# A change to a kernel

A Trainium2 kernel in Tile. Each change is traced through the code before it is run; then its result is given, and at the end why.

## The inputs

From the reference program:

~~~python
D_MODEL = 1024
BATCH = 1
SEQ = 256
DEPTH = 2
GRID_W = 64
CTX_LEN = 256
N_MIXERS = 2
N_HEADS = 16
N_KV_HEADS = 4
HEAD_DIM = D_MODEL // N_HEADS
GROUP = N_HEADS // N_KV_HEADS
Q_DIM = N_HEADS * HEAD_DIM
KV_DIM = N_KV_HEADS * HEAD_DIM
WINDOW = 128
BLOCK = 128
ROPE_THETA = 10000.0
ROPE_QUARTER = HEAD_DIM // 4
CONV_WIDTH = 3
D_FF = 2816
N_MOD = 9
RMS_EPS = 1e-6
NEG_INF = -1e30
HALF_STEP = 0.5
kernel_name = 'hybrid_shortconv_swa_macaron_dit'
_drawn_inputs = setup_inputs
def setup_inputs(seed: int = 0) -> dict:
    key = jax.random.key(seed)
    ks = jax.random.split(key, 16)
    n_conv = (DEPTH + 1) // N_MIXERS
    n_attn = DEPTH // N_MIXERS
    def w(k, shape, fan_in, gain=1.0):
        return gain * fan_in ** -0.5 * jax.random.normal(k, shape, jnp.float32)
    return {
        'x': jax.random.normal(ks[0], (BATCH, SEQ, D_MODEL), jnp.float32),
        'c': jax.random.normal(ks[1], (BATCH, D_MODEL), jnp.float32),
        'ctx': jax.random.normal(ks[2], (BATCH, CTX_LEN, D_MODEL), jnp.float32),
        'c_ctx': jax.random.normal(ks[3], (D_MODEL,), jnp.float32),
        'w_mod': w(ks[4], (DEPTH, D_MODEL, N_MOD * D_MODEL), D_MODEL, 0.5),
        'b_mod': 0.02 * jax.random.normal(ks[5], (DEPTH, N_MOD * D_MODEL), jnp.float32),
        'norm_g': 1.0 + 0.05 * jax.random.normal(ks[6], (DEPTH, 6, D_MODEL), jnp.float32),
        'ffn_w_gu': w(ks[7], (DEPTH, 2, D_MODEL, 2 * D_FF), D_MODEL),
        'ffn_w_down': w(ks[8], (DEPTH, 2, D_FF, D_MODEL), D_FF),
        'conv_w_in': w(ks[9], (n_conv, D_MODEL, 3 * D_MODEL), D_MODEL),
        'conv_w': w(ks[10], (n_conv, CONV_WIDTH, D_MODEL), CONV_WIDTH),
        'conv_w_out': w(ks[11], (n_conv, D_MODEL, D_MODEL), D_MODEL),
        'attn_w_qkv': w(ks[12], (n_attn, D_MODEL, Q_DIM + 2 * KV_DIM), D_MODEL),
        'attn_w_o': w(ks[13], (n_attn, Q_DIM, D_MODEL), Q_DIM),
        'attn_sink': 0.5 * jax.random.normal(ks[14], (n_attn, N_HEADS), jnp.float32),
    }
def setup_inputs(seed=0):
    import zlib
    import numpy as np
    out = dict(_drawn_inputs(seed))
    spreads = {}
    factors = {'attn_sink': 8.0}
    for name, (base, spread) in spreads.items():
        noise = np.random.default_rng([zlib.crc32(name.encode()), seed]).standard_normal(out[name].shape)
        drawn = base * np.exp(spread * noise) if base else spread * noise
        out[name] = __import__('jax').numpy.asarray(drawn.astype(out[name].dtype))
    for name, factor in factors.items():
        out[name] = (out[name] * factor).astype(out[name].dtype)
    return out
~~~

## The kernel

This version passes the check below.

~~~python
from contextlib import ExitStack
import numpy as np
import concourse.bass as bass
import concourse.bacc as bacc
import concourse.tile as tile
from concourse import mybir
from concourse.bass_utils import run_bass_kernel_spmd
from concourse.masks import make_identity
F32 = mybir.dt.float32
F32R = mybir.dt.float32r
BF16 = mybir.dt.bfloat16
AF = mybir.ActivationFunctionType
ALU = mybir.AluOpType
AX = mybir.AxisListType
P = 128
D = 1024
KT = D // P
S = 256
N = 2 * S
DFF = 2816
FT = DFF // P
CHUNKS = ((0, 8), (8, 15), (15, 22))
HQ, HKV, HD = 16, 4, 64
GRID_W = 64
EPS = 1e-6
SLOT = 8
RING = 8
RAW = 3
HEAD = 4
AT = (2.3, 3.6, 14.5, 15.7)
X = slice(0, S)
Z = slice(S, N)
ALL = slice(0, N)
MODS = [(0, 1, 1), (0, 0, 1), (0, 2, 1), (0, 4, 1), (0, 3, 1), (0, 5, 1), (0, 7, 1), (0, 6, 1), (0, 8, 1),
        (1, 1, 1), (1, 0, 1), (1, 2, 1), (1, 4, 1), (1, 3, 1), (1, 5, 0), (1, 7, 0), (1, 6, 0), (1, 8, 0)]
def q_perm():
    heads = []
    for t in range(8):
        p, j = divmod(t, 4)
        heads += [8 * p + j, 8 * p + 4 + j]
    return np.concatenate([np.arange(h * HD, (h + 1) * HD) for h in heads])
def tiles_of(w):
    k, m = w.shape
    return w.reshape(k // P, P, m // P, P).transpose(2, 0, 1, 3)
def slots_of(seq):
    n = seq.shape[0]
    return seq.reshape(n // SLOT, SLOT, P, P).transpose(0, 2, 1, 3).reshape(n // SLOT, P, SLOT * P)
def ffn_slots(w_gu, w_down):
    gu = tiles_of(w_gu)
    dn = tiles_of(w_down)
    out = []
    for a, b in CHUNKS:
        out.append(slots_of(np.stack([gu[a:b], gu[FT + a:FT + b]], 1).reshape(-1, P, P)))
        out.append(slots_of(dn[:, a:b].reshape(-1, P, P)))
    return out
def lay_out(i):
    f = np.float32
    w = []
    w += ffn_slots(i["ffn_w_gu"][0, 0], i["ffn_w_down"][0, 0])
    ci = tiles_of(i["conv_w_in"][0]).reshape(3, 8, KT, P, P)
    w.append(slots_of(ci[[1, 2, 0]].transpose(1, 0, 2, 3, 4).reshape(-1, P, P)))
    w.append(slots_of(tiles_of(i["conv_w_out"][0]).reshape(-1, P, P)))
    w += ffn_slots(i["ffn_w_gu"][0, 1], i["ffn_w_down"][0, 1])
    w += ffn_slots(i["ffn_w_gu"][1, 0], i["ffn_w_down"][1, 0])
    qkv = i["attn_w_qkv"][0]
    pm = q_perm()
    w.append(slots_of(tiles_of(np.concatenate([qkv[:, pm], qkv[:, D:D + 256]], 1)).reshape(-1, P, P)))
    v = qkv[:, D + 256:].reshape(2, 4, P, 256).transpose(0, 2, 1, 3).reshape(2, P, 1024)
    w.append(v)
    w.append(slots_of(tiles_of(i["attn_w_o"][0][pm]).reshape(-1, P, P)))
    w += ffn_slots(i["ffn_w_gu"][1, 1], i["ffn_w_down"][1, 1])
    wst = np.concatenate(w, 0)
    wm = i["w_mod"].reshape(2, D, 9, D).transpose(0, 2, 3, 1)
    wm = np.stack([wm[l, c] for l, c, _ in MODS]).reshape(len(MODS), KT, P, D)
    wm[0] = wm[0].reshape(D, D).T.reshape(KT, P, D)
    bm = i["b_mod"].reshape(2, 9, KT, P)
    bm = np.stack([bm[l, c] for l, c, _ in MODS]).transpose(2, 0, 1)
    ng = i["norm_g"].reshape(12, KT, P).transpose(2, 0, 1)
    cw = i["conv_w"][0].reshape(3, KT, P).transpose(2, 0, 1)
    xz = np.concatenate([i["x"][0], i["ctx"][0]], 0).reshape(N, KT, P).transpose(2, 1, 0)
    d = np.arange(HD)
    axis, half, quar = d // 32, (d // 16) % 2, d % 16
    tok = np.arange(S)
    inv = f(10000.0) ** (-(np.arange(16, dtype=f)) / f(16))
    pos = np.stack([(tok // GRID_W).astype(f), (tok % GRID_W).astype(f)])
    ang = pos[axis] * inv[quar][:, None]
    cos = np.tile(np.cos(ang), (2, 1)).astype(f)
    sin = np.tile(np.sin(ang), (2, 1)).astype(f)
    rot = np.zeros((P, P), f)
    for o in range(P):
        if half[o % HD] == 0:
            rot[o + 16, o] = -1.0
        else:
            rot[o - 16, o] = 1.0
    a = np.arange(P)
    m0 = np.where(a[None, :] <= a[:, None], 0.0, -1e30).astype(f)
    m1 = np.where(a[:, None] <= a[None, :], 0.0, -1e30).astype(f)
    cst = np.concatenate([cos, sin, cos * f(HD ** -0.5), sin * f(HD ** -0.5), rot, m0, m1], 1)
    cc = np.stack([i["c"].reshape(D), i["c_ctx"].reshape(D)])
    cp = cc.reshape(2, KT, P).transpose(2, 1, 0)
    vec = np.concatenate([cp.reshape(P, -1), bm.reshape(P, -1), ng.reshape(P, -1), cw.reshape(P, -1)], 1)
    arrays = dict(xz=xz, wst=wst, wmd=wm.reshape(-1, P, D), vec=vec, cst=cst, cc=cc.reshape(1, 2 * D),
                  snk=i["attn_sink"].reshape(1, HQ))
    return {k: np.ascontiguousarray(a) for k, a in arrays.items()}
class Kernel:
    def __init__(self, ctx, tc, a):
        self.tc, self.nc, self.a = tc, tc.nc, a
        nc = self.nc
        ent = ctx.enter_context
        self.cp = ent(tc.tile_pool(name="cp", bufs=1))
        self.ring = ent(tc.tile_pool(name="ring", bufs=RING))
        self.wk = ent(tc.tile_pool(name="wk", bufs=2))
        self.ps = ent(tc.tile_pool(name="ps", bufs=4, space=bass.MemoryType.PSUM))
        self.st = ent(tc.tile_pool(name="st", bufs=2, space=bass.MemoryType.PSUM))
        self.ut = ent(tc.tile_pool(name="ut", bufs=2, space=bass.MemoryType.PSUM))
        self.slot_at = 0
        self.slots = {}
        self.mod_at = 0
        self.mods = {}
        self.mod_due = None
        self.all_raw = 1 << 30
        cp = self.cp
        crow = []
        for v in range(2):
            t = self.ring.tile([1, D], F32, name="crow", tag="wmd", bufs=2)
            nc.sync.dma_start(out=t, in_=a["cc"][:, v * D:(v + 1) * D])
            crow.append(t)
        nvec = a["vec"].shape[1]
        self.vec = cp.tile([P, nvec], F32, name="vec")
        nc.sync.dma_start(out=self.vec, in_=a["vec"])
        n0 = 2 * KT
        nb = n0 + len(MODS) * KT
        self.bm = lambda m: self.vec[:, n0 + m * KT:n0 + (m + 1) * KT]
        self.g = lambda l, j: self.vec[:, nb + (6 * l + j) * KT:nb + (6 * l + j + 1) * KT]
        self.cw = lambda j, m: self.vec[:, nb + 96 + j * KT + m:nb + 96 + j * KT + m + 1]
        self.xra = cp.tile([P, KT, N], F32, name="xr")
        self.xr = [self.xra[:, k] for k in range(KT)]
        nc.sync.dma_start(out=self.xra[:, :, X], in_=a["xz"][:, :, X])
        self.ones = cp.tile([P, P], F32, name="ones")
        nc.gpsimd.memset(self.ones, 1.0)
        self.mean = cp.tile([P, 1], F32, name="mean")
        nc.gpsimd.memset(self.mean, 1.0 / D)
        self.mhalf = cp.tile([P, 2], F32, name="mhalf")
        nc.gpsimd.memset(self.mhalf, -0.5)
        self.ident = cp.tile([P, P], F32, name="ident")
        make_identity(nc, self.ident)
        self.sp = cp.tile([P, KT, 2], F32, name="sp")
        nc.scalar.activation(self.sp.rearrange("p k v -> p (k v)"), self.vec[:, 0:n0], AF.Silu)
        self.sc = [cp.tile([P, D], F32, name=f"sc{v}", tag=f"sc{v}") for v in range(2)]
        self.crow = crow
    def silu_rows(self, v):
        nc = self.nc
        for q in range(2):
            b = self.bank()
            nc.tensor.matmul(b, self.ones[0:1, :], self.crow[v][:, q * 512:(q + 1) * 512], start=True, stop=True)
            nc.scalar.activation(self.sc[v][:, q * 512:(q + 1) * 512], b, AF.Silu)
    def load(self):
        nc, s = self.nc, self.slot_at
        spare = s >= self.all_raw and s % 5 > 2
        self.slot_at += 1
        raw = self.ring.tile([P, SLOT * P], F32, name="raw", **(dict(tag="wmd", bufs=2) if spare else dict(tag="raw", bufs=RAW)))
        sub = nc.gpsimd if s < 4 else nc.vector
        nc.sync.dma_start(out=raw, in_=self.a["wst"][s])
        hi = self.ring.tile([P, SLOT * P], F32R, name="whi", tag="whi")
        lo = self.ring.tile([P, SLOT * P], F32R, name="wlo", tag="wlo")
        nc.scalar.activation(hi, raw, AF.Copy)
        sub.tensor_tensor(lo, raw, hi.bitcast(F32), ALU.subtract)
        return hi, lo
    def wtile(self, base, i):
        s, j = divmod(i, SLOT)
        s += base
        if s not in self.slots:
            assert s == self.slot_at, (s, self.slot_at)
            self.slots = {q: v for q, v in self.slots.items() if q > s - 12}
            self.slots[s] = self.load()
        hi, lo = self.slots[s]
        return hi[:, j * P:(j + 1) * P], lo[:, j * P:(j + 1) * P]
    def mod_fetch(self):
        m, j = divmod(self.mod_at, KT)
        self.mod_at += 1
        wt = self.ring.tile([P, D], F32, name="wmd", tag="wmd", bufs=2)
        self.nc.sync.dma_start(out=wt, in_=self.a["wmd"][m * KT + j])
        self.mod_due = (m, j, wt)
    def mod_step(self, last=False):
        nc = self.nc
        due = self.mod_due
        self.mod_due = None
        if not last:
            self.mod_fetch()
        if due is None:
            return
        m, j, wt = due
        l, c, both = MODS[m]
        if j == 0:
            self.mods[l, c] = [self.cp.tile([P, KT], F32, name=f"mod{l}_{c}_{v}") for v in range(1 + both)]
        for v in range(1 + both):
            self.dot(wt, v, self.bm(m)[:, j:j + 1], self.mods[l, c][v][:, j:j + 1])
        if j == KT - 1:
            for v in range(1 + both):
                t = self.mods[l, c][v]
                if c % 3 == 1:
                    nc.vector.scalar_tensor_tensor(t, t, 1.0, self.g(l, c // 3 * 2), ALU.add, ALU.mult)
                elif c % 3 == 2:
                    nc.vector.scalar_tensor_tensor(t, t, 1.0 if c == 5 else 0.5, self.g(l, c // 3 * 2 + 1),
                                                   ALU.mult, ALU.mult)
    def dot(self, wt, v, b, out):
        junk = self.wk.tile([P, D], BF16, name="junk", tag="junk", bufs=1)
        self.keep(self.nc.vector.tensor_tensor_reduce(junk, wt, self.sc[v], 1.0, b, ALU.mult, ALU.add, out))
    def keep(self, inst):
        self.tc.stamp_issue_order_token(inst.ins, "kept")
    def mods_until(self, n):
        while self.mod_at < n * KT:
            self.mod_step()
        if self.mod_due is not None:
            self.mod_step(True)
    def rms_of(self, parts):
        nc = self.nc
        prb = self.st.tile([P, 512], F32, name="prb", tag="st")
        pst = prb[:, S:S + 2]
        last = len(parts) - 1
        for t in range(2):
            for i, q in enumerate(parts):
                nc.tensor.matmul(pst[:, t:t + 1], q[:, t * P:(t + 1) * P], self.mean, start=i == 0, stop=i == last)
        ms = self.wk.tile([P, 2], F32, name="ms", tag="ms")
        nc.vector.tensor_scalar(ms, pst, EPS, None, ALU.add)
        r = self.wk.tile([P, 2], F32, name="rr", tag="rr")
        nc.gpsimd.tensor_tensor(r, ms, self.mhalf, ALU.pow)
        return prb, r
    def spread(self, prb, r):
        for t in range(2):
            self.nc.tensor.matmul(prb[:, t * P:(t + 1) * P], r[:, t:t + 1].to_broadcast([P, P]), self.ident,
                                  start=True, stop=True)
        return prb[:, :S]
    def half_bank(self):
        return self.ut.tile([P, 512], F32, name="ut", tag="ut")[:, :S]
    def new_h(self):
        self.h = [(self.cp.tile([P, N], F32R, name=f"hh{k}", tag=f"hh{k}"),
                   self.cp.tile([P, N], F32R, name=f"hl{k}", tag=f"hl{k}")) for k in range(KT)]
    def norms(self, v, y, parts, nxt, fold):
        nc = self.nc
        sl = (X, Z)[v]
        pr = self.rms_of(parts)
        yield
        r = self.spread(*pr)
        rb = r.rearrange("p (a s) -> p a s", a=1).to_broadcast([P, 2, S])
        for k in range(0, KT, 2):
            u = self.ut.tile([P, 512], F32, name="ut", tag="ut").rearrange("p (a s) -> p a s", a=2)
            xk = self.xra[:, k:k + 2, sl]
            nc.vector.tensor_mul(u, y[:, k:k + 2, sl], rb)
            nc.vector.tensor_add(xk, xk, u)
            if nxt is None:
                nc.sync.dma_start(out=self.a["out"][k:k + 2].rearrange("k p s -> p k s"), in_=xk)
                continue
            if k == 0:
                acc = sq = self.wk.tile([P, 2, S], F32, name="acc", tag="junk", bufs=1)
            else:
                sq = self.wk.tile([P, 2, S], F32, name="sq", tag="sq")
            nc.scalar.activation(sq, xk, AF.Square)
            if 0 < k < KT - 2:
                nc.gpsimd.tensor_tensor(acc, acc, sq, ALU.add)
        if nxt is None:
            return
        if fold:
            nc.vector.tensor_add(acc, acc, sq)
            nc.vector.tensor_add(acc[:, 0], acc[:, 0], acc[:, 1])
            parts = [acc[:, 0]]
        else:
            parts = [acc[:, 0], acc[:, 1], sq[:, 0], sq[:, 1]]
        yield
        pr = self.rms_of(parts)
        yield
        l, j = nxt
        a, sh = self.mods[l, 3 * j + 1][v], self.mods[l, 3 * j][v]
        r = self.spread(*pr)
        for k in range(KT):
            t = self.half_bank()
            hi, lo = self.h[k]
            nc.vector.scalar_tensor_tensor(t, self.xr[k][:, sl], a[:, k:k + 1], r, ALU.mult, ALU.mult)
            nc.scalar.activation(hi[:, sl], t, AF.Identity, bias=sh[:, k:k + 1])
            nc.vector.scalar_tensor_tensor(lo[:, sl], t, sh[:, k:k + 1], hi[:, sl].bitcast(F32), ALU.add,
                                           ALU.subtract)
    @staticmethod
    def weave(works, chain=None, at=()):
        at, t = list(at), 0.0
        for w in works:
            for us in w:
                t += us
                while at and t >= at[0]:
                    at.pop(0)
                    next(chain, None)
        for _ in chain or ():
            pass
    def groups(self, jobs, sl, rhs, base):
        nc = self.nc
        n = sl.stop - sl.start
        last = len(rhs) - 1
        for i, (rhi, rlo) in enumerate(rhs):
            for pt, w in jobs:
                whi, wlo = self.wtile(base, w + i)
                nc.tensor.matmul(pt[:, :n], whi, rhi[:, sl], start=i == 0, stop=False)
                nc.tensor.matmul(pt[:, :n], wlo, rhi[:, sl], start=False, stop=False)
                nc.tensor.matmul(pt[:, :n], whi, rlo[:, sl], start=False, stop=i == last)
            yield 3 * len(jobs) * n / 2350
    def bank(self):
        return self.ps.tile([P, 512], F32, name="mm", tag="mm")
    def hilo(self, pair, sl, src, sub=None, keep=False):
        hi, lo = pair
        self.nc.scalar.activation(hi[:, sl], src, AF.Copy)
        i = (sub or self.nc.vector).tensor_tensor(lo[:, sl], src, hi[:, sl].bitcast(F32), ALU.subtract)
        if keep:
            self.keep(i)
    def new_act(self, n):
        return [(self.cp.tile([P, N], F32R, name=f"ah{k}", tag=f"ah{k}"),
                 self.cp.tile([P, N], F32R, name=f"al{k}", tag=f"al{k}")) for k in range(n)]
    def new_y(self):
        return self.cp.tile([P, KT, N], F32, name="y", tag="y")
    def gate_up(self, sl, base, ms, act):
        nc = self.nc
        n = sl.stop - sl.start
        banks = [self.bank() for _ in range(2 * len(ms))]
        tiles = [(2 * m + q) * KT for m in ms for q in range(2)]
        if len(ms) == 1 and sl is ALL:
            for b, w in zip(banks, tiles):
                yield from self.groups([(b, w)], sl, self.h, base)
        else:
            for w in tiles:
                self.wtile(base, w)
            yield from self.groups(list(zip(banks, tiles)), sl, self.h, base)
        for i, m in enumerate(ms):
            pg, pu = banks[2 * i:2 * i + 2]
            sg = self.wk.tile([P, N], F32, name="sg", tag="tmp", bufs=3)
            nc.scalar.activation(sg[:, :n], pg[:, :n], AF.Silu)
            pr = self.wk.tile([P, N], F32, name="pr", tag="tmp", bufs=3)
            self.keep(nc.vector.tensor_mul(pr[:, :n], pu[:, :n], sg[:, :n]))
            self.hilo(act[m], sl, pr[:, :n], keep=True)
    def project(self, sl, base, m, nk, act, y, part, fin=None, fold=True):
        nc = self.nc
        n = sl.stop - sl.start
        p = self.bank()
        assert len(act) == nk
        yield from self.groups([(p, m * nk)], sl, act, base)
        ym = y[:, m, sl]
        if part in ("first", "only"):
            nc.scalar.activation(ym, p[:, :n], AF.Copy)
        else:
            self.keep(nc.vector.tensor_add(ym, ym, p[:, :n]))
        if part in ("last", "only"):
            parts, coef = fin
            if m == 0:
                parts.append(self.wk.tile([P, S], F32, name="accy", tag="accy0" if sl is X else "accy1", bufs=1))
                sq = parts[0]
            else:
                sq = self.wk.tile([P, S], F32, name="sqy", tag="sqy")
            nc.scalar.activation(sq, ym, AF.Square)
            if m == KT - 1 and not fold:
                parts.append(sq)
            elif m > 0:
                nc.gpsimd.tensor_tensor(parts[0], parts[0], sq, ALU.add)
            nc.scalar.activation(ym, ym, AF.Copy, scale=coef[:, m:m + 1])
    def tail(self, l, j, xz, base, nk, act, y, part, nxt):
        coef = self.mods[l, 3 * j + 2]
        parts = [[], []]
        if nxt is not None:
            self.new_h()
        works = [[self.project(sl, base, m, nk, act, y, part, (parts[v], coef[v]), xz) for m in range(KT)]
                 for v, sl in enumerate((X, Z)[:1 + xz])]
        self.weave(works[0])
        x = self.norms(0, y, parts[0], nxt, xz)
        if not xz:
            for _ in x:
                pass
            return None
        self.weave(works[1], x, AT)
        return self.norms(1, y, parts[1], nxt, True)
    def pacer(self, nmods, njobs):
        todo = nmods * KT - self.mod_at
        state = [0, 0]
        def pace(weight=1):
            state[0] += weight
            while state[1] < min(todo, -(-todo * state[0] // njobs)):
                self.mod_step()
                state[1] += 1
        return pace
    def ffn(self, l, j, xz, nxt, nmods, pending):
        first = l == 0 and j == 0
        base = 0 if first else self.slot_at
        y = self.new_y()
        full = ALL if xz else X
        pace = self.pacer(nmods, 2 * (22 - (2 if first else HEAD)) + 16)
        for ci, (a, b) in enumerate(CHUNKS):
            nk = b - a
            act = self.new_act(nk)
            m0 = 0
            if ci == 0:
                if first:
                    m0 = 2
                    self.weave([self.gate_up(ALL, base, range(m0), act)])
                elif xz:
                    m0 = HEAD
                    self.weave([self.gate_up(X, base, [m], act) for m in range(m0)], pending, AT)
                    self.weave([self.gate_up(Z, base, [m], act) for m in range(m0)])
            for m in range(m0, nk):
                self.weave([self.gate_up(full, base, [m], act)])
                pace(2)
            base += 2 * nk
            part = ("first", "mid", "last")[ci]
            if ci < 2:
                for m in range(KT):
                    self.weave([self.project(full, base, m, nk, act, y, part)])
                    pace()
            else:
                self.mods_until(nmods)
                rest = self.tail(l, j, xz, base, nk, act, y, part, nxt)
            base += nk
        return rest
    def conv(self, l, nxt, nmods, pending):
        nc = self.nc
        base = self.slot_at
        act = self.new_act(KT)
        y = self.new_y()
        pace = self.pacer(nmods, KT - 2)
        def mix(sl, m, cg, u, b):
            n = sl.stop - sl.start
            hs = slice(sl.start // S, sl.stop // S)
            nh = n // S
            cs = self.wk.tile([P, N], F32, name="sg", tag="tmp", bufs=3)
            nc.scalar.activation(cs[:, :n], cg[:, :n], AF.Copy)
            cu = self.wk.tile([P, 2, S + 2], F32, name="cu", tag="sq")
            nc.gpsimd.memset(cu[:, hs, 0:1], 0.0)
            nc.gpsimd.memset(cu[:, hs, S + 1:S + 2], 0.0)
            v3 = lambda t: t[:, :n].rearrange("p (h s) -> p h s", h=nh)
            nc.vector.tensor_mul(cu[:, hs, 1:S + 1], v3(u), v3(cs))
            t = self.wk.tile([P, N], F32, name="pr", tag="tmp", bufs=3)
            nc.scalar.activation(v3(t), cu[:, hs, 0:S], AF.Identity, scale=self.cw(0, m))
            nc.vector.scalar_tensor_tensor(v3(t), cu[:, hs, 1:S + 1], self.cw(1, m), v3(t), ALU.mult, ALU.add)
            nc.vector.scalar_tensor_tensor(v3(t), cu[:, hs, 2:S + 2], self.cw(2, m), v3(t), ALU.mult, ALU.add)
            nc.vector.tensor_mul(t[:, :n], b[:, :n], t[:, :n])
            self.hilo(act[m], sl, t[:, :n])
        def channel(sl, m):
            ps = [self.bank() for _ in range(3)]
            jobs = [(p, (3 * m + q) * KT) for q, p in enumerate(ps)]
            if sl is ALL:
                for q in jobs:
                    yield from self.groups([q], sl, self.h, base)
            else:
                for _, w in jobs:
                    self.wtile(base, w)
                yield from self.groups(jobs, sl, self.h, base)
            mix(sl, m, *ps)
        m0 = 2
        self.weave([channel(X, m) for m in range(m0)], pending, AT)
        self.weave([channel(Z, m) for m in range(m0)])
        for m in range(m0, KT):
            self.weave([channel(ALL, m)])
            pace()
        base += 3 * KT
        self.mods_until(nmods)
        return self.tail(l, 1, True, base, KT, act, y, "only", nxt)
    def attention(self, l, nxt, nmods, pending):
        nc, cp, wk = self.nc, self.cp, self.wk
        base = self.slot_at
        act = [(cp.tile([P, N], F32R, name=f"ah{k}", tag=f"ah{k}"),
                cp.tile([P, N], F32R, name=f"al{k}", tag=f"al{k}")) for k in range(KT)]
        rt = self.ring.tile([P, 4, S], F32, name="rtab", tag="raw", bufs=RAW)
        nc.sync.dma_start(out=rt, in_=self.a["cst"][:, :4 * S].rearrange("p (a s) -> p a s", a=4))
        rtab = [rt[:, 0:2], rt[:, 2:4]]
        msk = wk.tile([P, 3 * P], F32, name="msk", tag="junk", bufs=1)
        nc.scalar.dma_start(out=msk, in_=self.a["cst"][:, 4 * S:])
        rot = wk.tile([P, P], F32R, name="rot", tag="tmp", bufs=3)
        nc.scalar.activation(rot, msk[:, 0:P], AF.Copy)
        mib = wk.tile([P, 3 * P], BF16, name="mib", tag="tmp", bufs=3)
        mkb, idb = mib[:, :2 * P], mib[:, 2 * P:]
        nc.vector.tensor_copy(mkb, msk[:, P:])
        nc.vector.tensor_copy(idb, self.ident)
        snk = cp.tile([P, HQ], F32, name="snk")
        nc.scalar.dma_start(out=snk, in_=self.a["snk"].partition_broadcast(P))
        kt = []
        for i in range(2):
            t = cp.tile([P, 2, N], F32R, name="kt", tag=f"sc{i}")
            kt.append((t[:, 0], t[:, 1]))
        def rope(p, pair, tab):
            rh = wk.tile([P, S], F32R, name="rh", tag="sqy")
            rl = wk.tile([P, S], F32R, name="rl", tag="accy0", bufs=1)
            self.hilo((rh, rl), X, p[:, X])
            t1 = wk.tile([P, S], F32, name="t1", tag="sq")
            nc.scalar.activation(t1, p[:, X], AF.Copy)
            nc.gpsimd.tensor_tensor(t1, t1, tab[:, 0], ALU.mult)
            yield
            pr = self.bank()
            nc.tensor.matmul(pr[:, X], rot, rh, start=True, stop=False)
            nc.tensor.matmul(pr[:, X], rot, rl, start=False, stop=True)
            t2 = wk.tile([P, S], F32, name="t2", tag="sq")
            nc.vector.tensor_mul(t2, pr[:, X], tab[:, 1])
            nc.gpsimd.tensor_tensor(t1, t1, t2, ALU.add)
            self.hilo(pair, X, t1)
        self.all_raw = base
        turning = []
        def query(t):
            p = self.bank()
            for i, us in enumerate(self.groups([(p, t * KT)], X, self.h, base)):
                if i == 5 and turning:
                    next(turning.pop(), None)
                yield us
            turning.append(rope(p, act[t], rtab[1]))
            next(turning[0])
        def key(i):
            p = self.bank()
            for q, us in enumerate(self.groups([(p, (8 + i) * KT)], ALL, self.h, base)):
                if q == 3 and turning:
                    next(turning.pop(), None)
                yield us
            turning.append(rope(p, kt[i], rtab[0]))
            next(turning[0])
            self.hilo(kt[i], Z, p[:, Z])
        self.weave([query(t) for t in range(8)], pending, AT)
        self.weave([key(i) for i in range(2)])
        base += 10
        vt = cp.tile([P, 2, 4, HKV, P], F32R, name="vt", tag="y")
        vv = [[vt[:, i, t] for t in range(4)] for i in range(2)]
        nc.gpsimd.memset(vt.bitcast(F32), 0.0)
        vps = [self.bank() for _ in range(4)]
        for s in range(2):
            for t in range(4):
                if s == 0 and t == 1:
                    next(turning.pop(), None)
                for q in range(4):
                    k = 4 * s + q
                    if base + s not in self.slots:
                        self.slots[base + s] = self.load()
                    wh, wl = (w[:, q * S:(q + 1) * S] for w in self.slots[base + s])
                    hh, hl = (h[:, t * P:(t + 1) * P] for h in self.h[k])
                    nc.tensor.matmul(vps[t][:, X], hh, wh, start=k == 0, stop=False)
                    nc.tensor.matmul(vps[t][:, X], hl, wh, start=False, stop=False)
                    nc.tensor.matmul(vps[t][:, X], hh, wl, start=False, stop=k == KT - 1)
        base += 2
        for t in range(4):
            src = vps[t][:, X].rearrange("p (g e d) -> p g e d", e=2, d=HD)
            for e in range(2):
                dh = vv[0][t].rearrange("p (g e) c -> p g e c", e=2)[:, :, e, e * HD:(e + 1) * HD]
                dl = vv[1][t].rearrange("p (g e) c -> p g e c", e=2)[:, :, e, e * HD:(e + 1) * HD]
                nc.scalar.activation(dh, src[:, :, e], AF.Copy)
                nc.vector.tensor_tensor(dl, src[:, :, e], dh.bitcast(F32), ALU.subtract)
        units = [(p2, qb, e) for p2 in range(2) for qb in range(2) for e in range(2)]
        soft, turned, pos = {}, {}, {}
        def scores(i):
            p2, qb, e = units[i]
            g = 2 * p2 + e
            rows = slice(e * HD, (e + 1) * HD)
            m4, s4, n4, es, r4 = (wk.tile([P, 4], F32, name=n, tag=n) for n in ("m4", "s4", "n4", "es", "r4"))
            pe = []
            kh, kl = (w[rows, :] for w in kt[p2])
            for j in range(4):
                qh, ql = (w[rows, qb * P:(qb + 1) * P] for w in act[4 * p2 + j])
                sp = self.bank()
                nc.tensor.matmul(sp, qh, kh, start=True, stop=False)
                nc.tensor.matmul(sp, qh, kl, start=False, stop=False)
                nc.tensor.matmul(sp[:, (1 - qb) * P:(2 - qb) * P], idb, mkb[:, qb * P:(qb + 1) * P], start=False,
                                 stop=False)
                nc.tensor.matmul(sp, ql, kh, start=False, stop=True)
                h = 4 * g + j
                nc.vector.tensor_reduce(m4[:, j:j + 1], sp, AX.X, ALU.max)
                nc.vector.tensor_scalar(n4[:, j:j + 1], m4[:, j:j + 1], snk[:, h:h + 1], -1.0, ALU.max, ALU.mult)
                e_ = cp.tile([P, 512], F32, name="pe", tag=f"hh{(4 * i + j) % 8}")
                nc.scalar.activation(e_, sp, AF.Exp, bias=n4[:, j:j + 1], accum_out=s4[:, j:j + 1])
                pe.append(e_)
            nc.vector.tensor_add(es, snk[:, 4 * g:4 * g + 4], n4)
            nc.scalar.activation(es, es, AF.Exp)
            nc.vector.tensor_add(s4, s4, es)
            nc.vector.reciprocal(r4, s4)
            dg = cp.tile([P, 4, P], F32, name="dg4", tag=f"hl{6 + i % 2}")
            for j in range(4):
                nc.gpsimd.tensor_scalar(dg[:, j], self.ident, r4[:, j:j + 1], None, ALU.mult)
            soft[i] = pe, dg
        def turn(i):
            pe, dg = soft.pop(i)
            turned[i] = []
            for kc in range(4):
                tp = self.ut.tile([P, 512], F32, name="tp", tag="ut")
                for j in range(4):
                    nc.tensor.matmul(tp[:, j * P:(j + 1) * P], pe[j][:, kc * P:(kc + 1) * P], dg[:, j], start=True,
                                     stop=True)
                q = 2 * ((4 * i + kc) % 3)
                th = cp.tile([P, 512], F32R, name="th", tag=f"hl{q}")
                tl = cp.tile([P, 512], F32R, name="tl", tag=f"hl{q + 1}")
                self.hilo((th, tl), ALL, tp)
                turned[i].append((th, tl))
        def values(i):
            p2, qb, e = units[i]
            g = 2 * p2 + e
            if e == 0:
                pos[i // 2] = self.st.tile([P, 512], F32, name="po", tag="st")
            po = pos[i // 2]
            for kc, (th, tl) in enumerate(turned.pop(i)):
                nc.tensor.matmul(po, vv[0][kc][:, g], th, start=e == 0 and kc == 0, stop=False)
                nc.tensor.matmul(po, vv[1][kc][:, g], th, start=False, stop=False)
                nc.tensor.matmul(po, vv[0][kc][:, g], tl, start=False, stop=e == 1 and kc == 3)
            if e == 1:
                for j in range(4):
                    osl = slice(S + qb * P, S + (qb + 1) * P)
                    self.hilo(act[4 * p2 + j], osl, po[:, j * P:(j + 1) * P])
        scores(0)
        for i in range(len(units)):
            if i + 1 < len(units):
                scores(i + 1)
            if i > 0:
                values(i - 1)
            turn(i)
        values(len(units) - 1)
        self.mods_until(nmods)
        y = self.new_y()
        oact = [(hi[:, S:], lo[:, S:]) for hi, lo in act]
        self.tail(l, 1, False, base, KT, oact, y, "only", nxt)
    def start(self):
        nc = self.nc
        xn = self.new_y()
        b1 = self.cp.tile([P, KT, 1], F32, name="b1")
        nc.vector.tensor_scalar(b1[:, :, 0], self.bm(0), 1.0, None, ALU.add)
        sca = self.cp.tile([P, KT, 2], F32, name="sca")
        shi = self.cp.tile([P, KT, 2], F32, name="shi")
        for c, t in ((1, sca), (0, shi)):
            self.mods[0, c] = [t[:, :, v] for v in range(2)]
        self.new_h()
        def fetch(c, k, tag, bufs):
            wt = self.ring.tile([P, D], F32, name="wmd", tag=tag, bufs=bufs)
            nc.sync.dma_start(out=wt, in_=self.a["wmd"][c * KT + k])
            return wt
        scale = [fetch(0, k, "whi", RING) for k in range(KT)]
        shift = [fetch(1, 0, "wlo", RING)]
        nc.sync.dma_start(out=self.xra[:, :, Z], in_=self.a["xz"][:, :, Z])
        shift.append(fetch(1, 1, "wlo", RING))
        for i in range(2):
            shift.append(fetch(1, 2 + i, "wlo", RING))
            for q in range(2):
                self.wtile(0, (2 * i + q) * SLOT)
        for i in range(2):
            shift.append(fetch(1, 4 + i, "wmd", 2))
        for i in range(2):
            shift.append(fetch(1, 6 + i, "raw", RAW))
        def stats(v):
            h = (X, Z)[v]
            sq = [self.cp.tile([P, 2, S], F32, name="sq0", tag=f"a{'hl'[v]}{i}") for i in range(4)]
            for i in range(4):
                nc.scalar.activation(sq[i], self.xra[:, 2 * i:2 * i + 2, h], AF.Square)
            for i, q in ((0, 1), (2, 3), (0, 2)):
                nc.vector.tensor_add(sq[i], sq[i], sq[q])
            pr = self.rms_of([sq[0][:, 0], sq[0][:, 1]])
            yield
            r = self.spread(*pr)
            rb = r.rearrange("p (a s) -> p a s", a=1).to_broadcast([P, 2, S])
            for k in range(0, KT, 2):
                nc.vector.tensor_mul(xn[:, k:k + 2, h], self.xra[:, k:k + 2, h], rb)
            yield
        ps = [self.bank() for _ in range(2)]
        sx, sz = stats(0), stats(1)
        for k in range(KT):
            for q in range(2):
                nc.tensor.matmul(ps[q][0:2, :], self.sp[:, k], scale[k][:, q * 512:(q + 1) * 512], start=k == 0,
                                 stop=k == KT - 1)
            if k in (2, 4):
                next(sx)
            if k in (1, 3):
                self.silu_rows(k // 2)
        pt = self.st.tile([P, 512], F32, name="pt", tag="st")
        next(sz)
        for q in range(2):
            row = self.wk.tile([2, N], F32, name="row", tag="sq")
            nc.scalar.activation(row, ps[q][0:2, :], AF.Copy)
            for j in range(4):
                c = 8 * q + 2 * j
                nc.tensor.matmul(pt[:, c:c + 2], row[:, j * P:(j + 1) * P], self.ident[0:2, 0:2], start=True, stop=True)
        nc.vector.tensor_add(sca, pt[:, 0:16].rearrange("p (k v) -> p k v", v=2), b1.to_broadcast([P, KT, 2]))
        g = self.g(0, 0).rearrange("p (k o) -> p k o", o=1)
        nc.vector.tensor_mul(sca, sca, g.to_broadcast([P, KT, 2]))
        next(sz)
        for k in range(KT):
            for v in range(2):
                self.dot(shift[k], v, self.bm(1)[:, k:k + 1], shi[:, k, v:v + 1])
            t = self.wk.tile([P, N], F32, name="sq", tag="sq")
            for v, h in enumerate((X, Z)):
                nc.scalar.activation(t[:, h], xn[:, k, h], AF.Identity, scale=sca[:, k, v:v + 1],
                                     bias=shi[:, k, v:v + 1])
            self.hilo(self.h[k], ALL, t, nc.gpsimd)
        self.mod_at = 2 * KT
    def build(self):
        self.start()
        p = self.ffn(0, 0, True, (0, 1), 8, None)
        p = self.conv(0, (0, 2), 8, p)
        p = self.ffn(0, 2, True, (1, 0), 14, p)
        p = self.ffn(1, 0, True, (1, 1), 18, p)
        self.attention(1, (1, 2), 18, p)
        self.ffn(1, 2, False, None, 18, None)
        assert self.slot_at == self.a["wst"].shape[0], self.slot_at
        assert self.mod_at == len(MODS) * KT
def build(nc, shapes):
    a = {n: nc.dram_tensor("in_" + n, s, F32, kind="ExternalInput").ap() for n, s in shapes.items()}
    a["out"] = nc.dram_tensor("out_y", (KT, P, S), F32, kind="ExternalOutput").ap()
    with tile.TileContext(nc, schedule_with_timeline_sim=True) as tc, ExitStack() as ctx:
        ctx.enter_context(tc.manual_schedule(engines={mybir.EngineType.PE}))
        Kernel(ctx, tc, a).build()
def kernel(**inputs):
    arrays = lay_out({k: np.asarray(v) for k, v in inputs.items()})
    nc = bacc.Bacc("TRN2", target_bir_lowering=False, num_devices=1)
    build(nc, {n: v.shape for n, v in arrays.items()})
    r = run_bass_kernel_spmd(nc, [{"in_" + n: v for n, v in arrays.items()}], core_ids=[0])
    y = r.results[0]["out_y"]
    return np.ascontiguousarray(y.reshape(D, S).T).reshape(1, S, D)
~~~

## The check

Each version is built for the chip and then run in the instruction-level simulator with its race detector on. The run must end, and the outputs must be finite and agree with the reference within bounds. A version can fail by a data race, a semaphore race, a deadlock, NaN or inf, wrong values, a read of memory that it has not written, or a refusal by the build. The simulator fills memory that was never written with NaN and refuses most reads of bytes that still belong to an earlier tile. Tile gives a tile its slot at its first write; tiles of one tag take their slots in the order in which the code first writes them, while other ready work may be reordered; a deadlock over slots is found when the kernel is built.

## Change 1, to the kernel above

~~~diff
--- before.py
+++ after.py
@@ -64,9 +64,9 @@
     w += ffn_slots(i["ffn_w_gu"][1, 0], i["ffn_w_down"][1, 0])
     qkv = i["attn_w_qkv"][0]
     pm = q_perm()
-    w.append(slots_of(tiles_of(np.concatenate([qkv[:, pm], qkv[:, D:D + 256]], 1)).reshape(-1, P, P)))
+    q = slots_of(tiles_of(qkv[:, pm]).reshape(-1, P, P))
     v = qkv[:, D + 256:].reshape(2, 4, P, 256).transpose(0, 2, 1, 3).reshape(2, P, 1024)
-    w.append(v)
+    w += [q[:6], slots_of(tiles_of(qkv[:, D:D + 256]).reshape(-1, P, P)), v, q[6:]]
     w.append(slots_of(tiles_of(i["attn_w_o"][0][pm]).reshape(-1, P, P)))
     w += ffn_slots(i["ffn_w_gu"][1, 1], i["ffn_w_down"][1, 1])
     wst = np.concatenate(w, 0)
@@ -156,7 +156,7 @@
             nc.scalar.activation(self.sc[v][:, q * 512:(q + 1) * 512], b, AF.Silu)
     def load(self):
         nc, s = self.nc, self.slot_at
-        spare = s >= self.all_raw and s % 5 > 2
+        spare = s >= self.all_raw and s % 5 > 2 and not self.no_wmd[0] <= s < self.no_wmd[1]
         self.slot_at += 1
         raw = self.ring.tile([P, SLOT * P], F32, name="raw", **(dict(tag="wmd", bufs=2) if spare else dict(tag="raw", bufs=RAW)))
         sub = nc.gpsimd if s < 4 else nc.vector
@@ -494,35 +494,41 @@
             nc.gpsimd.tensor_tensor(t1, t1, t2, ALU.add)
             self.hilo(pair, X, t1)
         self.all_raw = base
+        self.no_wmd = (base + 12, base + 20)
         turning = []
-        def query(t):
-            p = self.bank()
-            for i, us in enumerate(self.groups([(p, t * KT)], X, self.h, base)):
-                if i == 5 and turning:
-                    next(turning.pop(), None)
+        def project(ts, sl, first, done):
+            banks = [self.bank() for _ in ts]
+            for i in range(len(ts)):
+                self.wtile(base, (first + i) * KT)
+            for i, us in enumerate(self.groups([(b, (first + j) * KT) for j, b in enumerate(banks)], sl, self.h, base)):
+                if i in (3, 5, 7) and turning:
+                    next(turning.pop(0), None)
                 yield us
-            turning.append(rope(p, act[t], rtab[1]))
-            next(turning[0])
-        def key(i):
-            p = self.bank()
-            for q, us in enumerate(self.groups([(p, (8 + i) * KT)], ALL, self.h, base)):
-                if q == 3 and turning:
-                    next(turning.pop(), None)
-                yield us
-            turning.append(rope(p, kt[i], rtab[0]))
-            next(turning[0])
-            self.hilo(kt[i], Z, p[:, Z])
-        self.weave([query(t) for t in range(8)], pending, AT)
-        self.weave([key(i) for i in range(2)])
-        base += 10
-        vt = cp.tile([P, 2, 4, HKV, P], F32R, name="vt", tag="y")
+            for t, b in zip(ts, banks):
+                done(t, b)
+        def query(ts, first):
+            def done(t, b):
+                turning.append(rope(b, act[t], rtab[1]))
+                next(turning[-1])
+            return project(ts, X, first, done)
+        def keyx(ts, first):
+            def done(t, b):
+                turning.append(rope(b, kt[t], rtab[0]))
+                next(turning[-1])
+            return project(ts, X, first, done)
+        def keyz(ts, first):
+            return project(ts, Z, first, lambda t, b: self.hilo(kt[t], Z, b[:, :S]))
+        self.weave([query((0, 1, 2), 0), query((3,), 3), query((4,), 4), query((5,), 5), keyx((0,), 6), keyx((1,), 7)],
+                   pending, AT)
+        self.weave([keyz((0,), 6), keyz((1,), 7)])
+        while turning:
+            next(turning.pop(0), None)
+        base += 8
+        vt = cp.tile([P, 2, 4, S], F32R, name="vt", tag="y")
         vv = [[vt[:, i, t] for t in range(4)] for i in range(2)]
-        nc.gpsimd.memset(vt.bitcast(F32), 0.0)
         vps = [self.bank() for _ in range(4)]
         for s in range(2):
             for t in range(4):
-                if s == 0 and t == 1:
-                    next(turning.pop(), None)
                 for q in range(4):
                     k = 4 * s + q
                     if base + s not in self.slots:
@@ -534,78 +540,83 @@
                     nc.tensor.matmul(vps[t][:, X], hh, wl, start=False, stop=k == KT - 1)
         base += 2
         for t in range(4):
-            src = vps[t][:, X].rearrange("p (g e d) -> p g e d", e=2, d=HD)
-            for e in range(2):
-                dh = vv[0][t].rearrange("p (g e) c -> p g e c", e=2)[:, :, e, e * HD:(e + 1) * HD]
-                dl = vv[1][t].rearrange("p (g e) c -> p g e c", e=2)[:, :, e, e * HD:(e + 1) * HD]
-                nc.scalar.activation(dh, src[:, :, e], AF.Copy)
-                nc.vector.tensor_tensor(dl, src[:, :, e], dh.bitcast(F32), ALU.subtract)
-        units = [(p2, qb, e) for p2 in range(2) for qb in range(2) for e in range(2)]
-        soft, turned, pos = {}, {}, {}
+            self.hilo((vv[0][t], vv[1][t]), X, vps[t][:, X])
+        units = [(p2, qb, jp) for p2 in range(2) for jp in range(2) for qb in range(2)]
+        soft, turned = {}, {}
         def scores(i):
-            p2, qb, e = units[i]
-            g = 2 * p2 + e
-            rows = slice(e * HD, (e + 1) * HD)
+            p2, qb, jp = units[i]
             m4, s4, n4, es, r4 = (wk.tile([P, 4], F32, name=n, tag=n) for n in ("m4", "s4", "n4", "es", "r4"))
-            pe = []
-            kh, kl = (w[rows, :] for w in kt[p2])
-            for j in range(4):
-                qh, ql = (w[rows, qb * P:(qb + 1) * P] for w in act[4 * p2 + j])
-                sp = self.bank()
-                nc.tensor.matmul(sp, qh, kh, start=True, stop=False)
-                nc.tensor.matmul(sp, qh, kl, start=False, stop=False)
-                nc.tensor.matmul(sp[:, (1 - qb) * P:(2 - qb) * P], idb, mkb[:, qb * P:(qb + 1) * P], start=False,
-                                 stop=False)
-                nc.tensor.matmul(sp, ql, kh, start=False, stop=True)
-                h = 4 * g + j
-                nc.vector.tensor_reduce(m4[:, j:j + 1], sp, AX.X, ALU.max)
-                nc.vector.tensor_scalar(n4[:, j:j + 1], m4[:, j:j + 1], snk[:, h:h + 1], -1.0, ALU.max, ALU.mult)
-                e_ = cp.tile([P, 512], F32, name="pe", tag=f"hh{(4 * i + j) % 8}")
-                nc.scalar.activation(e_, sp, AF.Exp, bias=n4[:, j:j + 1], accum_out=s4[:, j:j + 1])
-                pe.append(e_)
-            nc.vector.tensor_add(es, snk[:, 4 * g:4 * g + 4], n4)
+            pe = [None] * 4
+            rows = [slice(e * HD, (e + 1) * HD) for e in range(2)]
+            qs = slice(qb * P, (qb + 1) * P)
+            for jj in range(2):
+                sp = [self.bank() for _ in range(2)]
+                for a, (x, w) in enumerate(((0, 0), (0, 1), (1, 0))):
+                    for e in range(2):
+                        nc.tensor.matmul(sp[e], act[4 * p2 + 2 * jp + jj][x][rows[e], qs], kt[p2][w][rows[e], :],
+                                         start=a == 0, stop=False)
+                for e in range(2):
+                    nc.tensor.matmul(sp[e][:, (1 - qb) * P:(2 - qb) * P], idb, mkb[:, qs], start=False, stop=True)
+                for e in range(2):
+                    c = 2 * e + jj
+                    h = 4 * (2 * p2 + e) + 2 * jp + jj
+                    nc.vector.tensor_reduce(m4[:, c:c + 1], sp[e], AX.X, ALU.max)
+                    nc.vector.tensor_scalar(n4[:, c:c + 1], m4[:, c:c + 1], snk[:, h:h + 1], -1.0, ALU.max, ALU.mult)
+                    pe[c] = cp.tile([P, 512], F32, name="pe", tag=f"hh{(4 * i + c) % 8}")
+                    nc.scalar.activation(pe[c], sp[e], AF.Exp, bias=n4[:, c:c + 1], accum_out=s4[:, c:c + 1])
+            sk = snk[:, 8 * p2:8 * p2 + 8].rearrange("p (e j) -> p e j", e=2)[:, :, 2 * jp:2 * jp + 2]
+            nc.vector.tensor_add(es.rearrange("p (e j) -> p e j", e=2), sk, n4.rearrange("p (e j) -> p e j", e=2))
             nc.scalar.activation(es, es, AF.Exp)
             nc.vector.tensor_add(s4, s4, es)
             nc.vector.reciprocal(r4, s4)
-            dg = cp.tile([P, 4, P], F32, name="dg4", tag=f"hl{6 + i % 2}")
-            for j in range(4):
-                nc.gpsimd.tensor_scalar(dg[:, j], self.ident, r4[:, j:j + 1], None, ALU.mult)
+            dg = self.ring.tile([P, 4, P], F32, name="dg4", tag="wmd", bufs=2)
+            for c in range(4):
+                nc.gpsimd.tensor_scalar(dg[:, c], self.ident, r4[:, c:c + 1], None, ALU.mult)
             soft[i] = pe, dg
-        def turn(i):
-            pe, dg = soft.pop(i)
             turned[i] = []
-            for kc in range(4):
-                tp = self.ut.tile([P, 512], F32, name="tp", tag="ut")
-                for j in range(4):
-                    nc.tensor.matmul(tp[:, j * P:(j + 1) * P], pe[j][:, kc * P:(kc + 1) * P], dg[:, j], start=True,
-                                     stop=True)
-                q = 2 * ((4 * i + kc) % 3)
-                th = cp.tile([P, 512], F32R, name="th", tag=f"hl{q}")
-                tl = cp.tile([P, 512], F32R, name="tl", tag=f"hl{q + 1}")
-                self.hilo((th, tl), ALL, tp)
-                turned[i].append((th, tl))
-        def values(i):
-            p2, qb, e = units[i]
-            g = 2 * p2 + e
-            if e == 0:
-                pos[i // 2] = self.st.tile([P, 512], F32, name="po", tag="st")
-            po = pos[i // 2]
-            for kc, (th, tl) in enumerate(turned.pop(i)):
-                nc.tensor.matmul(po, vv[0][kc][:, g], th, start=e == 0 and kc == 0, stop=False)
-                nc.tensor.matmul(po, vv[1][kc][:, g], th, start=False, stop=False)
-                nc.tensor.matmul(po, vv[0][kc][:, g], tl, start=False, stop=e == 1 and kc == 3)
-            if e == 1:
-                for j in range(4):
+        def turn(i, kc):
+            pe, dg = soft[i]
+            tp = self.ut.tile([P, 512], F32, name="tp", tag="ut")
+            for c in range(4):
+                nc.tensor.matmul(tp[:, c * P:(c + 1) * P], pe[c][:, kc * P:(kc + 1) * P], dg[:, c], start=True,
+                                 stop=True)
+            q = 2 * kc
+            th = cp.tile([P, 512], F32R, name="th", tag=f"hl{q}")
+            tl = cp.tile([P, 512], F32R, name="tl", tag=f"hl{q + 1}")
+            self.hilo((th, tl), ALL, tp)
+            turned[i].append((th, tl))
+        def values(i, kc):
+            p2, qb, jp = units[i]
+            if kc == 0:
+                po[i] = self.st.tile([P, 512], F32, name="po", tag="st")[:, :S]
+            for a, (x, w) in enumerate(((0, 0), (0, 1), (1, 0))):
+                for e in range(2):
+                    g = 2 * p2 + e
+                    nc.tensor.matmul(po[i][e * HD:(e + 1) * HD], vv[w][kc][:, g * HD:(g + 1) * HD],
+                                     turned[i][kc][x][:, e * S:(e + 1) * S], start=kc == 0 and a == 0,
+                                     stop=kc == 3 and a == 2)
+            if kc == 3:
+                for jj in range(2):
                     osl = slice(S + qb * P, S + (qb + 1) * P)
-                    self.hilo(act[4 * p2 + j], osl, po[:, j * P:(j + 1) * P])
+                    self.hilo(act[4 * p2 + 2 * jp + jj], osl, po[i][:, jj * P:(jj + 1) * P])
+        po = {}
         scores(0)
+        self.weave([query((6,), 0)])
         for i in range(len(units)):
             if i + 1 < len(units):
                 scores(i + 1)
-            if i > 0:
-                values(i - 1)
-            turn(i)
-        values(len(units) - 1)
+            if i == 0:
+                self.weave([query((7,), 1)])
+            for kc in range(4):
+                if i > 0:
+                    values(i - 1, kc)
+                turn(i, kc)
+            if i == 0:
+                while turning:
+                    next(turning.pop(0), None)
+        for kc in range(4):
+            values(len(units) - 1, kc)
+        base += 2
         self.mods_until(nmods)
         y = self.new_y()
         oact = [(hi[:, S:], lo[:, S:]) for hi, lo in act]
~~~

### Trace

1. Inventory, in the diff's order.
 - `lay_out`: the slots become six q, two k, two v, two q, then `attn_w_o`.
 - `load`: `spare` gains a `no_wmd` window.
 - Projections: `query`/`key` become `project(ts, sl, first, done)`, with `query`, `keyx` and `keyz`. Up to three banks (tag `mm`) are taken at once, and up to three `rope` generators are queued in `turning`.
 - `vt` shrinks to [P,2,4,S] on tag `y`, and its memset goes.
 - `scores`: units are (p2, qb, jp), banks come in pairs, `pe` stays on `hh*`, and `dg4` moves to ring tag `wmd`.
 - `turn`/`values` work per kc, and `po` uses 64-partition outputs.
 - Driver: query 6 comes after `scores(0)`, and query 7 after `scores(1)`.

2. Slot numbering. One ffn takes 16+8+14+7+14+7 = 66 slots and conv takes 32. Attention base = 66+32+66+66 = 230. q0..5 sit at 230..235, k at 236..237, v at 238..239, q6..7 at 240..241 and w_o at 242..249. The code uses `first` 0,3,4,5,6,7 with base 230, v with base 238, then `query((6,), 0)` and `query((7,), 1)` with base 240. After `base += 2` it stands at 242. `wtile` asserts s == slot_at, and the load order is 230..241 in sequence. These agree.

3. `self.no_wmd` is not set in `__init__`. Can `load` read it too early? `s >= self.all_raw` is false while `all_raw` is 1<<30, and the `and` stops there. Attention sets both names before its first load.

4. Ring tag `wmd`, two buffers. Spare slots are those with s%5 > 2: 233, 234, 238, 239. Slots 240 and 241 have remainders 0 and 1, so they use tag `raw`. No weight needed by query 6 or 7 therefore queues behind `dg4` of units 0 and 1. `dg4` for unit i+1 waits for `turn(i-1, 3)`, which precedes it on PE. The w_o slots stay off `wmd` through the window. `dg4` is 2 KiB per partition against the tag's 4 KiB. Closed.

5. Ropes, first trip: `query((0, 1, 2), 0)`. `turning` is empty during its groups. At the end, `for t, b in zip(ts, banks): done(t, b)` runs, and each `done` appends a rope and advances it to its `yield`. Three first halves are issued with no second half between them.
 - Each first half does `t1 = wk.tile([P, S], F32, name="t1", tag="sq")` and writes it. It also takes `rh` on `sqy` (two buffers) and `rl` on `accy0` (one buffer).
 - Each second half writes `t2 = wk.tile(..., tag="sq")`, then `t1 = t1 + t2`, then `self.hilo(pair, X, t1)`.

6. Does `accy0` with one buffer lock? rl1 waits for the `rot, rl0` matmul. On PE that matmul comes in query 3's groups at i == 3 and needs only rh0, rl0 and a bank. Bank 0 is released by rope 0's own first-half reads. So this tag alone would only delay. The same holds for `sqy`.

7. Does tag `sq` lock? The pool is `tc.tile_pool(name="wk", bufs=2)` and no override is given. First writes in code order are t1_0, t1_1, t1_2, then t2_0 (called from query 3). Any earlier `sq` tiles of the pending norms chain are followed by their own readers, and `weave` exhausts that chain without help from the ropes.
 - t1_0 takes one buffer and t1_1 the other.
 - t1_2 needs one of them back. t1_0 is still read by the add with t2_0 and by the closing `hilo`, so its release needs t2_0 written.
 - t2_0 needs a buffer of the same tag and is first written after t1_2. t1_1 likewise waits for t2_1.
 Could reordering rescue it? Writes of one tag keep code order, so t2_0 cannot be placed ahead of t1_1. Even if t1_2 were skipped, both buffers would hold t1 tiles that each need a t2. The cycle is closed on every schedule. The old code had one rope outstanding, so t1 and t2 fitted the two buffers exactly.

8. The other projection details. `done` reads `b[:, X]` for keys, and `keyz` reads `b[:, :S]` written by `pt[:, :n]` with n = 256: right columns. k slots 236 and 237 stay in `self.slots` for `keyz`, where `wtile` with `first` 6 or 7 finds them. They lie within the eight-buffer `whi`/`wlo` ring. Fine.

9. `scores(0)` against queries 6 and 7. `pe[c] = cp.tile(..., tag=f"hh{(4 * i + c) % 8}")` takes hh0..hh3 in a one-buffer pool. These tags hold the high parts `self.h[0..3]`, which `project` reads for queries 6 and 7 through `self.groups(..., self.h, base)`. So the Exp of unit 0 must wait until query 7 has read these tiles.
 - That Exp reads `sp[e]`, so all four `mm` banks taken by `scores(0)` stay held.
 - `query((6,), 0)` starts with `banks = [self.bank() for _ in ts]`, whose first matmul needs one of those four.
 PE order is manual, so query 6 waits for a bank, the bank for Exp, Exp for hh0, and hh0 for queries 6 and 7. This is a second certain cycle, independent of step 7 and later in the code.

10. Values and scores legality. Scores read 64-row operands at start partition 0 or 64, each half writing its own bank. `po` has halves at partitions 0 and 64 of one bank. The Trainium skill's PSUM page says a first matmul clears written bits only in the bank and the quadrants it writes, so the `start` of e = 0 does not clear those of e = 1. Output rows e*64.. and columns jj*P map to head 4*(2*p2+e)+2*jp+jj, matching `q_perm` tile 4*p2+2*jp+jj. `turned[i][kc][x][:, e*S:(e+1)*S]` picks c = 2e, 2e+1, consistent.

11. `vt` without memset: `hilo` writes all 256 columns of each tile in both halves, and `values` reads only those. No unwritten read.

12. Ranking. Two slot cycles hold on every schedule: first tag `sq` with three open ropes, then `hh0..3` with the `mm` banks around query 6. Arithmetic, layout and bounds look sound, but no run would reach them. The forecast is that the build finds a slot deadlock at the first three-query group.

Verdict before the run: it deadlocks (chance of passing: 3 in 100).

### Result

The version deadlocked.

~~~text
DeadlockException: Deadlock detected!
Tile t1_11327 (needed by I-11328, InstActivation from kernel.py::486) is waiting for a slot of tag 'sq' of pool 'wk' (bufs=2); all of that tag's slots are held by t1_11313, t1_11320.
Tile mm_11377 (needed by I-11378, InstMatmult from kernel.py::490) is waiting for a slot of tag 'mm' (without tag= or offset=, a tile's tag is its name) of pool 'ps' (bufs=4); all of that tag's slots are held by mm_11185, mm_11330, mm_11349, mm_11363.
Tile rl_11386 (needed by I-11388, InstTensorTensor from kernel.py::309) is waiting for a slot of tag 'accy0' of pool 'wk' (bufs=1); all of that tag's slots are held by rl_11324.
Tile whi_12832 (needed by I-12834, InstActivation from kernel.py::166) is waiting for a slot of tag 'whi' (without tag= or offset=, a tile's tag is its name) of pool 'ring' (bufs=8); all of that tag's slots are held by whi_11395, whi_11441, whi_11494, whi_11574, whi_11686, whi_11740, whi_11853, whi_11941.
Tile raw_12901 (needed by I-12902, InstDMACopy from kernel.py::163) is waiting for a slot of tag 'raw' (without tag= or offset=, a tile's tag is its name) of pool 'ring' (bufs=3); all of that tag's slots are held by raw_12830, raw_12865, rtab_11170.
If the tiles on a line above must be live at the same time, raise bufs= for their tag or give some of them another tag.
  line 714, in kernel: build(nc, {n: v.shape for n, v in arrays.items()})
  line 708, in build: with tile.TileContext(nc, schedule_with_timeline_sim=True) as tc, ExitStack() as ctx:
~~~

## Trying a fix

Step 7 found it: t1_11327 waits on sq, held by t1_11313 and t1_11320, while rl_11386 on accy0 only queues behind. Moving t1 after the yield needs no SBUF. Step 9's cycle is also cured: units 0 and 1 keep their Exp results off hh.

~~~diff
--- before.py
+++ after.py
@@ -483,8 +483,8 @@
             rl = wk.tile([P, S], F32R, name="rl", tag="accy0", bufs=1)
             self.hilo((rh, rl), X, p[:, X])
+            yield
             t1 = wk.tile([P, S], F32, name="t1", tag="sq")
             nc.scalar.activation(t1, p[:, X], AF.Copy)
             nc.gpsimd.tensor_tensor(t1, t1, tab[:, 0], ALU.mult)
-            yield
             pr = self.bank()
             nc.tensor.matmul(pr[:, X], rot, rh, start=True, stop=False)
@@ -552,4 +552,5 @@
             for jj in range(2):
                 sp = [self.bank() for _ in range(2)]
+                pair = self.ring.tile([P, 2, 512], F32, name="pe", tag=("whi", "wlo")[jj]) if i < 2 else None
                 for a, (x, w) in enumerate(((0, 0), (0, 1), (1, 0))):
                     for e in range(2):
@@ -563,5 +564,5 @@
                     nc.vector.tensor_reduce(m4[:, c:c + 1], sp[e], AX.X, ALU.max)
                     nc.vector.tensor_scalar(n4[:, c:c + 1], m4[:, c:c + 1], snk[:, h:h + 1], -1.0, ALU.max, ALU.mult)
-                    pe[c] = cp.tile([P, 512], F32, name="pe", tag=f"hh{(4 * i + c) % 8}")
+                    pe[c] = pair[:, e] if i < 2 else cp.tile([P, 512], F32, name="pe", tag=f"hh{(4 * i + c) % 8}")
                     nc.scalar.activation(pe[c], sp[e], AF.Exp, bias=n4[:, c:c + 1], accum_out=s4[:, c:c + 1])
             sk = snk[:, 8 * p2:8 * p2 + 8].rearrange("p (e j) -> p e j", e=2)[:, :, 2 * jp:2 * jp + 2]
~~~

Each second half now opens t1 and t2 alone, so two sq buffers suffice; three waiting ropes keep three mm banks and query 3 takes the fourth, returned by each t1 copy. Units 0 and 1 hold one 4 KiB buffer each of whi and wlo, leaving six for slots 240 and 241, so query 7 no longer blocks their Exp. No tag grows. The remaining risk is hidden code: float32r outputs at partition 64 and the partial-column stop. Chance of passing: 66 in 100.

The patched version was refused by the build.

~~~text
DOES NOT COMPILE: (Matmult: I-12076)Source Kernel "kernel:"File "kernel.py",line 596 [INTERNAL_ERROR] [NCC_IXCG864] ISA check failed
 6# 0x000055FB35BC359B in bin/walrus_driver
[cut]
~~~

### A second try, on top of the first

The first try's fault is gone: the build finds no slot deadlock, and code generation refuses a matmul that the deadlock hid. Counted from the diff's hunk headers, plus the one line added for `pair`, line 596 is the matmul in `values`. The message is cut and names no field. It likely objects to the output `po[i][e * HD:(e + 1) * HD]`: at e = 1 a float32r matmul with 64 stationary columns starts at partition 64, while the Trainium skill's PSUM page says float32r matmuls force all column groups. Every other float32r output here starts at partition 0. The change set this off when it dropped the zero-padded `vt`. A repair must write all 128 rows: padding each group to 128 columns lets e = 0 and e = 1 accumulate into one `po` with one start.

~~~diff
--- before.py
+++ after.py
@@ -525,5 +525,6 @@
             next(turning.pop(0), None)
         base += 8
-        vt = cp.tile([P, 2, 4, S], F32R, name="vt", tag="y")
+        vt = cp.tile([P, 2, 4, HKV, P], F32R, name="vt", tag="y")
+        nc.gpsimd.memset(vt.bitcast(F32), 0.0)
         vv = [[vt[:, i, t] for t in range(4)] for i in range(2)]
         vps = [self.bank() for _ in range(4)]
@@ -541,5 +542,10 @@
         base += 2
         for t in range(4):
-            self.hilo((vv[0][t], vv[1][t]), X, vps[t][:, X])
+            src = vps[t][:, X].rearrange("p (g e d) -> p g e d", e=2, d=HD)
+            for e in range(2):
+                dh = vv[0][t].rearrange("p (g e) c -> p g e c", e=2)[:, :, e, e * HD:(e + 1) * HD]
+                dl = vv[1][t].rearrange("p (g e) c -> p g e c", e=2)[:, :, e, e * HD:(e + 1) * HD]
+                nc.scalar.activation(dh, src[:, :, e], AF.Copy)
+                nc.vector.tensor_tensor(dl, src[:, :, e], dh.bitcast(F32), ALU.subtract)
         units = [(p2, qb, jp) for p2 in range(2) for jp in range(2) for qb in range(2)]
         soft, turned = {}, {}
@@ -594,7 +600,7 @@
                 for e in range(2):
                     g = 2 * p2 + e
-                    nc.tensor.matmul(po[i][e * HD:(e + 1) * HD], vv[w][kc][:, g * HD:(g + 1) * HD],
-                                     turned[i][kc][x][:, e * S:(e + 1) * S], start=kc == 0 and a == 0,
-                                     stop=kc == 3 and a == 2)
+                    nc.tensor.matmul(po[i], vv[w][kc][:, g],
+                                     turned[i][kc][x][:, e * S:(e + 1) * S], start=kc == 0 and a == 0 and e == 0,
+                                     stop=kc == 3 and a == 2 and e == 1)
             if kc == 3:
                 for jj in range(2):
~~~

Each stationary operand now has 128 columns and each output starts at partition 0, the form that the first kernel built. Zero columns leave the other half unchanged, so 24 matmuls sum into one bank under a single start. `vt` needs 16 KiB per partition, exactly what tag y already holds for y, and it is cleared before it is filled. What remains unproved is the score group, whose last matmul stops only 128 columns, and the values, since no run has reached them. Chance of passing: 82 in 100.

The patched version passed the check.

The run confirms that both faults are gone together: the build finishes and the values agree, though the patched version was not run on a chip. It cures them. It gives up the smaller `vt`, its missing memset and the half-height `po`, and a waiting rope now keeps its `mm` bank. Moving units 0 and 1 off `hh` was never tested alone, and blaming the output's start partition was an inference. The pass fits it but does not prove it: the patch changed the start partition and the number of stationary columns together, so the try's word that a repair "must write all 128 rows" is not shown either.

## Why change 1 failed

The slot deadlock follows from one rule of the stated check: tiles of one tag are first written in code order, so a later `t2` cannot pass an earlier `t1` that waits. In the original kernel `query(t)` kept one rope open, so one `t1` and one `t2` fitted the two buffers. Change 1 opens three `t1` tiles before the first `t2`, and the third waits for a buffer that only a later `t2` can free.

The runs showed a second fault behind it, a refusal at the `values` matmul. The likely rule is that a float32r matmul has to write from partition 0 here: the Trainium skill's PSUM page says that such matmuls force the full column-group mask, which would leave no room for an output that starts in the upper column groups. The message names neither a field nor the value of `e`. The original kernel met the rule with a `vt` padded by zeros to 128 columns per group, so each `po` output had full height, and the two values of `e` shared one start and one stop.

On a chip. The build stops while the instructions are being ordered, so no program exists and nothing reaches a chip.

The trace in hindsight. Steps 2, 5 and 7 hold, and step 7 decided the first fault. Recounts agree: 66+32+66+66 = 230, w_o at 242 to 249, spare slots 233, 234, 238 and 239. Step 6's bank and `accy0` waits appear only as consequences. Step 9's second cycle follows from the code, but it is not in the message and was not run alone; the patched version avoids it with `whi` and `wlo` buffers. Step 10 weighed the half-partition `po` by its written bits and heads to which it maps, but not by whether a float32r output may start at partition 64. The build refused that matmul, so step 12's view that the layout looked sound was too wide. Full-height outputs passed.

To carry over. When a change batches generators that pause half-way, look for a tag on which the second half must open a further tile before the tiles open at the pause are released. For such a tag, count those open tiles, times the generators queued, plus that further tile, against its `bufs`. A tag that only the first half opens, such as `accy0`, may have fewer buffers than generators, as long as the second half that releases its tile can still run. When it also moves a matmul's output to another start partition, check that the operand dtype allows that column tile, apart from whether the sums come out right.
